# A change to a kernel

A Trainium2 kernel in Tile. Each change is traced through the code before it is run; then its result is given, and at the end why.

## The inputs

From the reference program:

~~~python
D_MODEL = 1024
BATCH = 1
SEQ = 256
DEPTH = 2
CHUNK = 64
D_FF = 4096
LN_EPS = 1e-5
NORM_EPS = 1e-6
H_A = 4
DK_A = 128
DV_A = 128
CONV_K = 4
A_QK = H_A * DK_A
A_V = H_A * DV_A
H_B = 4
D_B = 128
B_PREV = 8
REL_CLIP = 128
B_W = H_B * D_B
H_C = 8
HKV_C = 2
G_C = H_C // HKV_C
D_C = 64
WINDOW = 128
C_PREV = WINDOW // CHUNK
C_Q = H_C * D_C
C_KV = HKV_C * D_C
N_BRANCH = 3
IN_SPLITS = (A_QK, A_QK, A_V, H_A, H_A, A_V, B_W, B_W, B_W, C_Q, C_KV, C_KV)
D_IN = sum(IN_SPLITS)
kernel_name = 'hybrid_chunk_streaming_block'
_drawn_inputs = setup_inputs
def setup_inputs(seed: int = 0) -> dict:
    key = jax.random.key(seed)
    keys = list(jax.random.split(key, 32))
    f32 = jnp.float32
    L, D = DEPTH, D_MODEL
    sub_scale = (8.0 * DEPTH) ** -0.25
    def nrm(shape, scale):
        return jax.random.normal(keys.pop(), shape, f32) * scale
    def gain(shape):
        return 1.0 + nrm(shape, 0.02)
    x = nrm((BATCH, SEQ, D), 1.0)
    ln1_g = gain((L, D))
    ln1_b = nrm((L, D), 0.02)
    w_ff1_in = nrm((L, D, 2 * D_FF), D ** -0.5)
    w_ff1_out = nrm((L, D_FF, D), D_FF ** -0.5 * sub_scale)
    w_in = nrm((L, D, D_IN), D ** -0.5)
    b_in = nrm((L, D_IN), 0.02)
    conv_w = nrm((L, CONV_K, 2 * A_QK + A_V), CONV_K ** -0.5)
    a_log = jnp.log(jax.random.uniform(keys.pop(), (L, H_A), f32, 1.0, 16.0))
    dt = jnp.exp(jax.random.uniform(keys.pop(), (L, H_A), f32, math.log(1e-3), math.log(1e-1)))
    dt_bias = dt + jnp.log(-jnp.expm1(-dt))
    gdn_norm_g = gain((L, DV_A))
    rel_bias = nrm((L, H_B, CHUNK + REL_CLIP), 0.1)
    sinks = nrm((L, H_C), 0.5)
    w_gate = nrm((L, D, N_BRANCH * D), D ** -0.5)
    b_gate = nrm((L, N_BRANCH * D), 0.02)
    w_br_a = nrm((L, A_V, D), A_V ** -0.5 * sub_scale)
    w_br_b = nrm((L, B_W, D), B_W ** -0.5 * sub_scale)
    w_br_c = nrm((L, C_Q, D), C_Q ** -0.5 * sub_scale)
    w_out = nrm((L, D, D), D ** -0.5 * sub_scale)
    ln2_g = gain((L, D))
    ln2_b = nrm((L, D), 0.02)
    w_ff2_in = nrm((L, D, 2 * D_FF), D ** -0.5)
    w_ff2_out = nrm((L, D_FF, D), D_FF ** -0.5 * sub_scale)
    ln3_g = gain((L, D))
    ln3_b = nrm((L, D), 0.02)
    return {'x': x, 'ln1_g': ln1_g, 'ln1_b': ln1_b, 'w_ff1_in': w_ff1_in, 'w_ff1_out': w_ff1_out,
            'w_in': w_in, 'b_in': b_in, 'conv_w': conv_w, 'a_log': a_log, 'dt_bias': dt_bias,
            'gdn_norm_g': gdn_norm_g, 'rel_bias': rel_bias, 'sinks': sinks, 'w_gate': w_gate,
            'b_gate': b_gate, 'w_br_a': w_br_a, 'w_br_b': w_br_b, 'w_br_c': w_br_c, 'w_out': w_out,
            'ln2_g': ln2_g, 'ln2_b': ln2_b, 'w_ff2_in': w_ff2_in, 'w_ff2_out': w_ff2_out,
            'ln3_g': ln3_g, 'ln3_b': ln3_b}
def setup_inputs(seed=0):
    import zlib
    import numpy as np
    out = dict(_drawn_inputs(seed))
    spreads = {}
    factors = {'b_in': 8.0,
     'a_log': 3.836,
     'gdn_norm_g': 41.926,
     'rel_bias': 8.0,
     'sinks': 35.649,
     'b_gate': 8.0,
     'w_br_b': 2.682}
    for name, (base, spread) in spreads.items():
        noise = np.random.default_rng([zlib.crc32(name.encode()), seed]).standard_normal(out[name].shape)
        drawn = base * np.exp(spread * noise) if base else spread * noise
        out[name] = jnp.asarray(drawn.astype(out[name].dtype))
    for name, factor in factors.items():
        out[name] = (out[name] * factor).astype(out[name].dtype)
    return out
~~~

## The kernel

This version passes the check below.

~~~python
import numpy as np
import concourse.bacc as _bacc
import concourse.bass as bass
import concourse.tile as tile
from concourse import mybir
from concourse.bass_utils import run_bass_kernel_spmd
F32 = mybir.dt.float32
F32R = mybir.dt.float32r
AF = mybir.ActivationFunctionType
ALU = mybir.AluOpType
AX = mybir.AxisListType
L = 2
D = 1024
S = 256
DFF = 4096
CH = 64
ALPHA = (2.0 * L) ** 0.25
NG1 = 648
NG2 = 29
NG2P = 14
C_ID, C_SU, C_ON, C_INC, C_STR, C_LV, C_ABS, C_EYE = 0, 128, 256, 512, 576, 640, 768, 1152
NCONST = 1408
P_B2, P_BG, P_CW, P_NG = 0, 29, 53, 101
NPAR = 102
R_AL, R_DT, R_SK, R_B1 = 0, 4, 8, 16
NROW = 16 + NG1
def _constants():
    c = np.zeros((128, NCONST), np.float32)
    p = np.arange(128)
    same = (p[:, None] // CH) == (p[None, :] // CH)
    c[:, C_ID:C_ID + 128] = np.eye(128)
    c[:, C_SU:C_SU + 128] = same & (p[:, None] > p[None, :])
    c[0:64, C_ON:C_ON + 128] = 1.0
    c[64:128, C_ON + 128:C_ON + 256] = 1.0
    i = np.arange(CH)
    c[:, C_INC:C_INC + 64] = i[None, :] >= (p[:, None] % CH)
    c[:, C_STR:C_STR + 64] = i[None, :] > (p[:, None] % CH)
    for n, s in enumerate((16, 32)):
        r, q = p[:, None] % CH, i[None, :]
        m = (r // (2 * s) == q // (2 * s)) & ((r // s) % 2 == 0) & ((q // s) % 2 == 1)
        c[:, C_LV + 64 * n:C_LV + 64 * n + 64] = m
    k0 = np.arange(128)
    k1 = np.arange(256)
    for col, q, k in ((0, p, k0), (128, p + 128, k1)):
        dc = q[:, None] // CH - k[None, :] // CH
        d = np.abs(q[:, None] - k[None, :]).astype(np.float32)
        c[:, C_ABS + col:C_ABS + col + len(k)] = np.where((dc >= 0) & (dc <= 2), d, 1e30)
    c[:, C_EYE:C_EYE + 256] = np.eye(16).reshape(1, 256)
    return c
def _g2_columns():
    r = np.arange(128)
    t = []
    for h in range(4):
        t += [512 + 128 * h + r, 128 * h + r]
    t += [1024 + 128 * h + r for h in range(4)]
    t += [1544 + 128 * h + r for h in range(4)]
    for h in range(4):
        t += [2056 + 128 * h + r, 2568 + 128 * h + r]
    t += [4104 + r]
    for g in range(4):
        t += [3592 + ((r // 64) * 4 + g) * 64 + r % 64]
    return np.concatenate(t)
def _g1_columns():
    return np.concatenate([np.arange(1536, 1544), np.arange(4232, 4360), np.arange(3080, 3592)])
class Ring:
    def __init__(self, nc, pool):
        self.nc = nc
        self.pool = pool
    def tile(self, n=2048):
        return self.pool.tile([128, n], F32, tag="raw", name="raw")
    def half(self, raw, w, tags=("hi", "lo")):
        nc = self.nc
        hi = self.pool.tile([128, w], F32R, tag=tags[0], name="hi")
        lo = self.pool.tile([128, w], F32R, tag=tags[1], name="lo")
        nc.scalar.activation(out=hi, in_=raw, func=AF.Copy)
        nc.vector.tensor_tensor(out=lo, in0=raw, in1=hi.bitcast(F32), op=ALU.subtract)
        return hi, lo
    def chunk(self, src, n=2048, w=1024, tags=None):
        raw = self.tile(n)
        self.last = self.nc.sync.dma_start(out=raw, in_=src)
        return [self.half(raw[:, j * w:j * w + w], w, tags[j] if tags else ("hi", "lo")) for j in range(n // w)]
RING = ("hi", "lo")
EXTRA = (("kd", "vn"), ("oa", "vz"))
OTHER = (("ob0", "ob1"), ("oc0", "oc1"))
NLAST = 6
NFIRST = 3
TAIL = 2
class Build:
    def __init__(self, nc, tc, pool, psum, dram, a):
        self.nc, self.tc, self.pool, self.psum, self.a = nc, tc, pool, psum, a
        self.ring = Ring(nc, pool)
        self.con = pool.tile([128, NCONST], F32, name="con")
        self.nh = pool.tile([128, 16], F32, name="nh")
        nc.vector.memset(self.nh, -0.5)
        self.en = pool.tile([128, 8], F32, name="en")
        nc.vector.memset(self.en, float(np.e))
        self.dram = [dram.tile([128, 512], F32, tag=f"d{i}", name=f"d{i}") for i in range(3)]
        self.ident = self.con[:, C_ID:C_ID + 128]
        self.xh = pool.tile([128, 8, S], F32R, name="xh")
        self.xl = pool.tile([128, 8, S], F32R, name="xl")
        self.xs = [[x[:, k] for k in range(8)] for x in (self.xh, self.xl)]
        self.x = pool.tile([128, 2, D], F32, name="x")
    def tl(self, shape, tag, dt=F32):
        return self.pool.tile(shape, dt, tag=tag, name=tag)
    def ps(self, shape, tag):
        return self.psum.tile(shape, F32, tag=tag, name=tag)
    def split(self, hi, lo, src, scale=1.0):
        nc = self.nc
        nc.scalar.activation(out=hi, in_=src, func=AF.Copy, scale=scale)
        if scale == 1.0:
            nc.vector.tensor_tensor(out=lo, in0=src, in1=hi.bitcast(F32), op=ALU.subtract)
        else:
            nc.vector.scalar_tensor_tensor(out=lo, in0=src, scalar=scale, in1=hi.bitcast(F32), op0=ALU.mult, op1=ALU.subtract)
    def first(self, wi):
        nc = self.nc
        nc.scalar.activation(out=self.tl([128, 16], "pq"), in_=self.nh, func=AF.Silu)
        x0 = self.tl([128, 8, S], "kq")
        raw = [self.ring.tile() for j in range(2)]
        for k in range(8):
            j, c = k // 4, slice(k % 4 * 512, k % 4 * 512 + 512)
            nc.sync.dma_start(out=x0[:, k], in_=self.a["xT"][:, k])
            nc.sync.dma_start(out=raw[j][:, c], in_=wi[j][:, c])
        ps = [self.ps([128, S], "acc") for n in range(4)]
        hl = None
        for k in range(8):
            self.split(self.xh[:, k], self.xl[:, k], x0[:, k])
            if k % 2 == 0:
                hl = [self.tl([128, 2, 4, 128], n, F32R) for n in RING]
            c = slice(k % 4 * 512, k % 4 * 512 + 512)
            self.split(hl[0][:, k % 2], hl[1][:, k % 2], raw[k // 4][:, c].rearrange("p (n c) -> p n c", n=4))
            for n in range(4):
                self.mm3(ps[n], hl[0][:, k % 2, n], hl[1][:, k % 2, n], self.xh[:, k], self.xl[:, k], k == 0, k == 7)
        return ps
    def second(self):
        nc = self.nc
        nc.sync.dma_start(out=self.con, in_=self.a["con"])
        for t in range(2):
            nc.sync.dma_start(out=self.x[:, t], in_=self.a["x"][t * 128:(t + 1) * 128, :])
        self.residual()
    def third(self):
        nc = self.nc
        z = self.tl([128, 512], "sq")
        nc.vector.memset(z, 0.0)
        for i in (1, 2):
            nc.sync.dma_start(out=self.dram[i], in_=z)
    def residual(self):
        for t in range(2):
            self.nc.gpsimd.tensor_scalar(out=self.x[:, t], in0=self.x[:, t], scalar1=ALPHA, scalar2=None, op0=ALU.mult)
    def mm3(self, out, wh, wl, xh, xl, start, stop):
        mm = self.nc.tensor.matmul
        mm(out, wh, xh, start=start, stop=False)
        mm(out, wh, xl, start=False, stop=False)
        mm(out, wl, xh, start=False, stop=stop)
    def wide(self, out, w, xh, xl, nk):
        n = 0
        for hi, lo in w:
            for o in range(0, hi.shape[1], 128):
                ct, k = divmod(n, nk)
                self.mm3(out[:, ct], hi[:, o:o + 128], lo[:, o:o + 128], xh[k], xl[k], k == 0, k == nk - 1)
                n += 1
    def rows(self, acc, t, g, w, start, stop, hs=(0, 1)):
        mm = self.nc.tensor.matmul
        c = slice(t * 128, t * 128 + 128)
        n = acc[0].shape[1]
        for i, (x, y) in enumerate(((g[0], w[0]), (g[0], w[1]), (g[1], w[0]))):
            for h in hs:
                mm(acc[h], x[:, c], y[:, h * n:h * n + n], start=start and i == 0, stop=stop and i == 2)
    def finish(self, acc, gs, ws, scale, gb, last, start=False):
        n = len(ws)
        for t in range(2):
            for i in range(n - TAIL):
                self.rows(acc[t], t, gs[i], ws[i], start and i == 0, False)
            for h in range(2):
                for i in range(n - TAIL, n):
                    self.rows(acc[t], t, gs[i], ws[i], False, i == n - 1, (h,))
            self.norm(t, acc[t], scale, gb, last)
        if not last:
            self.residual()
    def ffn(self, wi, wo, lnp, first, last):
        nc = self.nc
        if not first:
            lng = self.load_ln(lnp)
        acc = None
        g = []
        def gate(gg, gate, up):
            s = self.tl(list(gg.shape), "cv")
            nc.scalar.activation(out=s, in_=gate, func=AF.Silu)
            nc.vector.tensor_tensor(out=gg, in0=s, in1=up, op=ALU.mult)
        n0 = 2 if first else NFIRST
        if first:
            ps = self.first(wi)
            for u in range(2):
                gg = self.tl([128, S], "th")
                gate(gg, ps[2 * u], ps[2 * u + 1])
                t = self.tl([128, 2, S], "g", F32R)
                self.split(t[:, 0], t[:, 1], gg)
                g.append((t[:, 0], t[:, 1]))
        else:
            tags = (OTHER + (RING,) * 4)[:2 * n0]
            ws, ps = [], []
            for u in range(n0):
                ws.append(self.ring.chunk(wi[u], tags=tags[2 * u:2 * u + 2]))
                ps.append(self.ps([128, 2, S], "acc" if u < 2 else "mm"))
                g.append(self.tl([128, 2, S], "g", F32R))
            for t in range(2):
                c = slice(t * 128, t * 128 + 128)
                for u in range(n0):
                    for k in range(8):
                        hi, lo = [w[:, (k % 4) * S:(k % 4) * S + S] for w in ws[u][k // 4]]
                        self.mm3r(ps[u][:, t], self.xs[0][k][:, c], self.xs[1][k][:, c], hi, lo, k == 0, k == 7)
                    gg = self.tl([128, 128], "th")
                    gate(gg, ps[u][:, t, 0:128], ps[u][:, t, 128:256])
                    tp = self.ps([128, 128], "sm")
                    nc.tensor.transpose(tp, gg, self.ident)
                    self.split(g[u][:, 0, c], g[u][:, 1, c], tp)
            g = [(t[:, 0], t[:, 1]) for t in g]
        for u in range(n0, 32):
            w = self.ring.chunk(wi[u])
            if first and u in (6, 8, 10):
                with self.tc.issue_after(self.ring.last.ins):
                    if u == 6:
                        self.second()
                    elif u == 8:
                        self.third()
                    else:
                        lng = self.load_ln(lnp, nc.sync)
            ps = self.ps([128, 2, S], "mm")
            self.wide(ps, w, self.xs[0], self.xs[1], 8)
            gg = self.tl([128, S], "th")
            gate(gg, ps[:, 0], ps[:, 1])
            t = self.tl([128, 2, S], "g", F32R)
            self.split(t[:, 0], t[:, 1], gg)
            g.append((t[:, 0], t[:, 1]))
            j = u // 2 - 1
            if u % 2 == 1 and u >= 3 and 2 * j < 32 - NLAST:
                if acc is None:
                    acc = [[self.ps([128, 512], "acc") for h in range(2)] for t in range(2)]
                for i, w in enumerate(self.ring.chunk(wo[j])):
                    for t in range(2):
                        self.rows(acc[t], t, g[2 * j + i], w, j == 0 and i == 0, False)
        tags = (EXTRA + (RING,) * 4)[:NLAST]
        ws = []
        for n in range(NLAST // 2):
            ws += self.ring.chunk(wo[16 - NLAST // 2 + n], tags=tags[2 * n:2 * n + 2])
        self.finish(acc, g[32 - NLAST:], ws, 0.5, lng, last)
    def mm3r(self, out, xh, xl, wh, wl, start, stop):
        mm = self.nc.tensor.matmul
        mm(out, xh, wh, start=start, stop=False)
        mm(out, xh, wl, start=False, stop=False)
        mm(out, xl, wh, start=False, stop=stop)
    def load_ln(self, lnp, q=None):
        gb = self.tl([128, 2, D], "kq")
        for i in range(2):
            (q or self.nc.gpsimd).dma_start(out=gb[:, i], in_=lnp[i].partition_broadcast(128))
        return gb
    def norm(self, t, acc, scale, gb, last):
        nc = self.nc
        y = self.x[:, t]
        st = self.tl([128, 2, 6], "st")
        hs = [slice(h * 512, h * 512 + 512) for h in range(2)]
        for h, c in enumerate(hs):
            nc.vector.scalar_tensor_tensor(out=y[:, c], in0=acc[h], scalar=scale, in1=y[:, c], op0=ALU.mult, op1=ALU.add)
            nc.vector.bn_stats(out=st[:, h], in_=y[:, c])
        mv = self.tl([128, 2], "mv")
        nc.vector.bn_aggr(out=mv, in_=st)
        ve = self.tl([128, 1], "ve")
        nc.vector.tensor_scalar(out=ve, in0=mv[:, 1:2], scalar1=1e-5, scalar2=None, op0=ALU.add)
        rs = self.tl([128, 1], "rs")
        nc.gpsimd.tensor_tensor(out=rs, in0=ve, in1=self.nh[:, 0:1], op=ALU.pow)
        for h, c in enumerate(hs):
            nc.vector.scalar_tensor_tensor(out=y[:, c], in0=y[:, c], scalar=mv[:, 0:1], in1=gb[:, 0, c], op0=ALU.subtract, op1=ALU.mult)
        for h, c in enumerate(hs):
            nc.vector.scalar_tensor_tensor(out=y[:, c], in0=y[:, c], scalar=rs, in1=gb[:, 1, c], op0=ALU.mult, op1=ALU.add)
            if last:
                nc.sync.dma_start(out=self.a["out"][t * 128:(t + 1) * 128, c], in_=y[:, c])
                continue
            tp = self.ps([128, 4, 128], "sm")
            for k in range(4):
                nc.tensor.transpose(tp[:, k], y[:, h * 512 + k * 128:h * 512 + k * 128 + 128], self.ident)
            k = slice(4 * h, 4 * h + 4)
            q = slice(t * 128, t * 128 + 128)
            self.split(self.xh[:, k, q], self.xl[:, k, q], tp)
    def pow(self, out, in_, n):
        self.nc.gpsimd.tensor_tensor(out=out, in0=in_, in1=self.nh[:, 0:n], op=ALU.pow)
    def diagonal(self, d, i):
        return bass.AP(d.tensor, d.offset + (i // 4) * 64 * 512 + (i % 4) * (16 * 512 + 16), [[64, 8], [512, 16], [1, 16]])
    def exp8(self, out, in_):
        self.nc.gpsimd.tensor_tensor(out=out, in0=self.en.rearrange("p (t h) -> p t h", t=2), in1=in_, op=ALU.pow)
    def mixer(self, l):
        nc, a = self.nc, self.a
        V, A, G, T = nc.vector, nc.scalar, nc.gpsimd, nc.tensor
        tl, ps, ring, con = self.tl, self.ps, self.ring, self.con
        xh, xl = self.xh, self.xl
        par = tl([128, NPAR], "par")
        q0 = nc.sync if l == 0 else G
        q0.dma_start(out=par, in_=a["par"][l])
        row = tl([128, NROW], "row")
        q0.dma_start(out=row, in_=a["row"][l].partition_broadcast(128))
        hbg = tl([128, 24], "hbg")
        V.tensor_scalar(out=hbg, in0=par[:, P_BG:P_BG + 24], scalar1=0.5, scalar2=None, op0=ALU.mult)
        b2 = par[:, P_B2:P_B2 + NG2]
        pg = [[ps([128, 324], "acc") for h in range(2)] for t in range(2)]
        ws = []
        tags = OTHER + (RING,) * 6
        for j in range(4):
            ws += ring.chunk(a["wg1"][l, j], 2 * NG1, NG1, tags[2 * j:2 * j + 2])
        for t, k in [(0, k) for k in range(7)] + [(1, 0), (0, 7)] + [(1, k) for k in range(1, 8)]:
            self.rows(pg[t], t, (xh[:, k], xl[:, k]), ws[k], k == 0, k == 7)
        g1 = tl([128, 2, NG1], "g1")
        for t in range(2):
            for h in range(2):
                w = slice(h * 324, h * 324 + 324)
                V.tensor_tensor(out=g1[:, t, w], in0=pg[t][h], in1=row[:, R_B1 + h * 324:R_B1 + h * 324 + 324], op=ALU.add)
        vb = g1[:, :, 136:648]
        vc = g1[:, :, 8:136]
        be = tl([128, 2, 4], "be")
        V.tensor_scalar(out=be, in0=g1[:, :, 0:4], scalar1=-1.0, scalar2=None, op0=ALU.mult)
        self.exp8(be, be)
        V.tensor_scalar(out=be, in0=be, scalar1=1.0, scalar2=None, op0=ALU.add)
        V.reciprocal(out=be, in_=be)
        xx = tl([128, 2, 4], "xx")
        V.tensor_tensor(out=xx, in0=g1[:, :, 4:8], in1=row[:, R_DT:R_DT + 4].unsqueeze(1).to_broadcast([128, 2, 4]), op=ALU.add)
        ee = tl([128, 2, 4], "ee")
        V.scalar_tensor_tensor(out=ee, in0=xx, scalar=-1.0, in1=xx, op0=ALU.mult, op1=ALU.min)
        self.exp8(ee, ee)
        sd = tl([128, 2, 4], "sd")
        V.tensor_scalar(out=sd, in0=ee, scalar1=2.0, scalar2=None, op0=ALU.add)
        V.reciprocal(out=sd, in_=sd)
        sv = tl([128, 2, 4], "sv")
        V.tensor_tensor(out=sv, in0=ee, in1=sd, op=ALU.mult)
        s2 = tl([128, 2, 4], "s2")
        V.tensor_tensor(out=s2, in0=sv, in1=sv, op=ALU.mult)
        lp = tl([128, 2, 4], "lp")
        V.tensor_scalar(out=lp, in0=s2, scalar1=1.0 / 15, scalar2=None, op0=ALU.mult)
        for n in (13, 11, 9, 7, 5, 3):
            V.scalar_tensor_tensor(out=lp, in0=lp, scalar=1.0 / n, in1=s2, op0=ALU.add, op1=ALU.mult)
        V.scalar_tensor_tensor(out=lp, in0=lp, scalar=1.0, in1=sv, op0=ALU.add, op1=ALU.mult)
        V.tensor_scalar(out=xx, in0=xx, scalar1=0.0, scalar2=None, op0=ALU.max)
        V.scalar_tensor_tensor(out=xx, in0=lp, scalar=2.0, in1=xx, op0=ALU.mult, op1=ALU.add)
        ea = tl([128, 4], "ea")
        G.tensor_tensor(out=ea, in0=self.en[:, 0:4], in1=row[:, R_AL:R_AL + 4], op=ALU.pow)
        gt = tl([128, 2, 4], "gt")
        V.scalar_tensor_tensor(out=gt, in0=xx, scalar=-1.0, in1=ea.unsqueeze(1).to_broadcast([128, 2, 4]), op0=ALU.mult, op1=ALU.mult)
        g8 = gt.rearrange("p t h -> p (t h)")
        def m64(c0):
            return con[:, c0:c0 + 64].unsqueeze(1).to_broadcast([128, 8, 64])
        gm = tl([128, 8, 64], "gm")
        V.tensor_tensor(out=gm, in0=g8.unsqueeze(2).to_broadcast([128, 8, 64]), in1=m64(C_INC), op=ALU.mult)
        pd = ps([128, 8, 64], "acc")
        T.matmul(pd, con[:, C_SU:C_SU + 128], gm, start=True, stop=True)
        de = tl([128, 8, 64], "dec")
        A.activation(out=de, in_=pd, func=AF.Exp)
        di = tl([128, 8, 64], "dec")
        V.tensor_tensor(out=di, in0=de, in1=m64(C_INC), op=ALU.mult)
        V.tensor_tensor(out=de, in0=de, in1=m64(C_STR), op=ALU.mult)
        psx = ps([128, 8], "acc")
        T.matmul(psx, con[:, C_SU:C_SU + 128], g8, start=True, stop=True)
        sfx = tl([128, 8], "sfx")
        A.activation(out=sfx, in_=psx, func=AF.Exp)
        eg = []
        egl = tl([128, 4, 4], "egl")
        for cc in range(2):
            pe = ps([128, 8, 64], "acc")
            T.matmul(pe, con[:, C_ON + 128 * cc:C_ON + 128 * cc + 128], gm, start=True, stop=True)
            e = tl([128, 2, 4, 64], "eg")
            A.activation(out=e, in_=pe.rearrange("p (t h) i -> p t h i", t=2), func=AF.Exp)
            eg.append(e)
            V.tensor_copy(out=egl.rearrange("p (t c) h -> p t c h", c=2)[:, :, cc], in_=e[:, :, :, 63])
        def proj(j):
            w = ring.chunk(a["wg2"][l, j])
            pj = ps([128, 2, S], "mm")
            self.wide(pj, w, self.xs[0], self.xs[1], 8)
            return pj
        def conv(pj, j, outs):
            for i in range(2):
                cin = tl([128, 3 + S], "cin")
                G.memset(cin[:, 0:3], 0.0)
                A.activation(out=cin[:, 3:], in_=pj[:, i], func=AF.Identity, bias=b2[:, 2 * j + i:2 * j + i + 1])
                cv = tl([128, S], "cv")
                w = par[:, P_CW + 4 * (2 * j + i):P_CW + 4 * (2 * j + i) + 4]
                A.activation(out=cv, in_=cin[:, 3:3 + S], func=AF.Copy, scale=w[:, 3:4])
                for q in (2, 1, 0):
                    V.scalar_tensor_tensor(out=cv, in0=cin[:, q:q + S], scalar=w[:, q:q + 1], in1=cv, op0=ALU.mult, op1=ALU.add)
                th = tl([128, S], "th")
                A.activation(out=th, in_=cv, func=AF.Tanh, scale=0.5)
                outs[i](th, cv)
        def put_kq(h, s):
            def put(th, cv):
                v = [x.rearrange("p (t c i) -> p t c i", t=2, c=2) for x in (th, cv)]
                for cc in range(2):
                    V.scalar_tensor_tensor(out=kq[:, h, :, cc, s ^ cc], in0=v[0][:, :, cc], scalar=1.0, in1=v[1][:, :, cc], op0=ALU.add, op1=ALU.mult)
            return put
        def put_v(vt, h):
            def put(th, cv):
                V.scalar_tensor_tensor(out=vt[:, h], in0=th, scalar=1.0, in1=cv, op0=ALU.add, op1=ALU.mult)
            return put
        def silu2(j):
            pj = proj(j)
            z2 = self.z2
            for i in range(2):
                zz = tl([128, S], "cv")
                A.activation(out=zz, in_=pj[:, i], func=AF.Identity, bias=b2[:, 2 * j + i:2 * j + i + 1])
                th = tl([128, S], "th")
                A.activation(out=th, in_=zz, func=AF.Tanh, scale=0.5)
                V.scalar_tensor_tensor(out=z2[:, 2 * (j - 6) + i], in0=th, scalar=1.0, in1=zz, op0=ALU.add, op1=ALU.mult)
        tt = (slice(0, 128), slice(128, 384))
        def softmax(s, sink):
            nm = tl([128, 2], "nm")
            sm = tl([128, 2], "sum")
            rs = tl([128, 2], "rsum")
            for t in range(2):
                V.tensor_reduce(out=nm[:, t:t + 1], in_=s[:, tt[t]], axis=AX.X, op=ALU.max, negate=True)
            if sink is not None:
                V.tensor_scalar(out=nm, in0=nm, scalar1=sink[1], scalar2=None, op0=ALU.min)
            for t in range(2):
                A.activation(out=s[:, tt[t]], in_=s[:, tt[t]], func=AF.Exp, bias=nm[:, t:t + 1], accum_out=sm[:, t:t + 1])
            if sink is not None:
                es = tl([128, 2], "es")
                A.activation(out=es, in_=nm, func=AF.Exp, bias=sink[0])
                V.tensor_tensor(out=sm, in0=sm, in1=es, op=ALU.add)
            V.reciprocal(out=rs, in_=sm)
            for t in range(2):
                V.tensor_scalar(out=s[:, tt[t]], in0=s[:, tt[t]], scalar1=rs[:, t:t + 1], scalar2=None, op0=ALU.mult)
            pt = ps([128, 3, 128], "sm")
            for i in range(3):
                T.transpose(pt[:, i], s[:, i * 128:i * 128 + 128], self.ident)
            pT = tl([128, 3, 128], "pT")
            A.activation(out=pT, in_=pt, func=AF.Copy)
            return pT.rearrange("p c i -> p (c i)")
        def scores(q, k):
            sc = ps([128, 384], "sm")
            T.matmul(sc[:, 0:128], q[:, 0:128], k[:, 0:128], start=True, stop=True)
            T.matmul(sc[:, 128:384], q[:, 128:256], k, start=True, stop=True)
            return sc
        def values(po, v, pT):
            T.matmul(po, v(0), pT[:, 0:256], start=True, stop=False, skip_group_check=True)
            T.matmul(po[:, 128:256], v(1), pT[:, 256:384], start=False, stop=True, skip_group_check=True)
        def keep(outs, n, po):
            if n % 2 == 0:
                outs.append(tl([128, 2, 2, S], outs[0] + str(n // 2), F32R))
            o = outs[-1][:, n % 2]
            self.split(o[:, 0], o[:, 1], po)
        def kept(outs):
            return [(o[:, i, 0], o[:, i, 1]) for o in outs[1:] for i in range(2)]
        obb, oc = ["ob"], ["oc"]
        def head_b(h):
            pj = proj(8 + h)
            qk = tl([128, 2, S], "qk")
            for i in range(2):
                A.activation(out=qk[:, i], in_=pj[:, i], func=AF.Identity, bias=b2[:, 16 + 2 * h + i:17 + 2 * h + i])
            s = tl([128, 384], "s")
            (q0 if h == 0 else G).dma_start(out=s, in_=a["rb"][l, h])
            sc = scores(qk[:, 0], qk[:, 1])
            V.scalar_tensor_tensor(out=s, in0=sc, scalar=128.0 ** -0.5, in1=s, op0=ALU.mult, op1=ALU.add)
            G.memset(s[0:64, 64:128], -1e30)
            G.memset(s[0:64, 320:384], -1e30)
            pT = softmax(s, None)
            po = ps([128, S], "sm")
            values(po, lambda t: vb[:, t, h * 128:h * 128 + 128], pT)
            keep(obb, h, po)
        kc = tl([128, S], "kc")
        nsk = tl([128, 8], "nsk")
        V.tensor_scalar(out=nsk, in0=row[:, R_SK:R_SK + 8], scalar1=-1.0, scalar2=None, op0=ALU.mult)
        def group_c(g, qc):
            pTs = []
            for kv in range(2):
                hd = kv * 4 + g
                r = slice(kv * 64, kv * 64 + 64)
                sc = scores(qc[r], kc[r])
                s = tl([128, 384], "s")
                V.scalar_tensor_tensor(out=s, in0=con[:, C_ABS:C_ABS + 384], scalar=-(2.0 ** -(hd + 1)), in1=sc, op0=ALU.mult, op1=ALU.add)
                pTs.append(softmax(s, (row[:, R_SK + hd:R_SK + hd + 1], nsk[:, hd:hd + 1])))
            po = ps([128, S], "sm")
            for j in range(2):
                for kv in range(2):
                    r = slice(kv * 64, kv * 64 + 64)
                    T.matmul(po[r, 128 * j:], vc[:, j, r], pTs[kv][:, 256 * j:256 + 128 * j], start=j == 0, stop=j == 1, skip_group_check=True)
            keep(oc, g, po)
        def proj_c(j):
            pj = proj(j) if j < 14 else None
            if j == 14:
                w = ring.chunk(a["wg2l"][l], 1024)
                pj = ps([128, 2, S], "mm")
                self.wide(pj, w, self.xs[0], self.xs[1], 8)
            qk = tl([128, 2, S], "qk")
            for i in range(1 if j == 14 else 2):
                n = 2 * j + i
                if n == 24:
                    A.activation(out=kc, in_=pj[:, 0], func=AF.Identity, bias=b2[:, 24:25])
                else:
                    V.tensor_scalar(out=qk[:, i], in0=pj[:, i], scalar1=b2[:, n:n + 1], scalar2=0.125, op0=ALU.add, op1=ALU.mult)
                    group_c(n - 25, qk[:, i])
        tg = {}
        def gates(b, j):
            w = ring.chunk(a["wgt"][l, b, j])
            pj = ps([128, 2, S], "mm")
            self.wide(pj, w, self.xs[0], self.xs[1], 8)
            t = tl([128, 2, S], "g")
            for q in range(2):
                ct = 8 * b + 2 * j + q
                A.activation(out=t[:, q], in_=pj[:, q], func=AF.Tanh, scale=0.5, bias=hbg[:, ct:ct + 1])
            tg[b, j] = t
        def branch(b, o):
            for j in range(2):
                for i, w in enumerate(ring.chunk(a["wbr"][l, b, j])):
                    pj = ps([128, 2, S], "mm")
                    self.wide(pj, [w], [x[0] for x in o], [x[1] for x in o], 4)
                    t = tg[b, 2 * j + i]
                    V.scalar_tensor_tensor(out=t, in0=t, scalar=1.0, in1=pj, op0=ALU.add, op1=ALU.mult)
                    if b != 1:
                        m = tg[1, 2 * j + i]
                        V.tensor_tensor(out=m, in0=m, in1=t, op=ALU.add)
        kq = tl([128, 4, 2, 2, 2, 64], "kq")
        pq = tl([128, 16], "pq")
        conv(proj(0), 0, [put_kq(0, 0), put_kq(0, 1)])
        gates(1, 0)
        head_b(0)
        conv(proj(1), 1, [put_kq(1, 0), put_kq(1, 1)])
        gates(1, 1)
        proj_c(12)
        conv(proj(2), 2, [put_kq(2, 0), put_kq(2, 1)])
        gates(1, 2)
        head_b(1)
        conv(proj(3), 3, [put_kq(3, 0), put_kq(3, 1)])
        gates(1, 3)
        kd = tl([128, 2, 4, 128], "kd")
        jk = tl([128, 128], "th")
        for c in range(4):
            t, cc = c // 2, c % 2
            r = slice(cc * 64, cc * 64 + 64)
            tp = ps([128, 4, 128], "acc")
            for h in range(4):
                T.transpose(tp[:, h], kq[:, h, t, cc].rearrange("p s i -> p (s i)"), self.ident)
            for h in range(4):
                A.activation(out=jk, in_=tp[:, h], func=AF.Square, accum_out=pq[:, c * 4 + h:c * 4 + h + 1])
            V.tensor_tensor(out=kd[r, t], in0=tp[r], in1=sfx[r, 4 * t:4 * t + 4].unsqueeze(2).to_broadcast([64, 4, 128]), op=ALU.mult)
        t16 = tl([128, 2, 2, 4], "t16")
        pqv = pq.rearrange("p (t c h) -> p t c h", t=2, c=2)
        for rr in range(2):
            r = slice(rr * 64, rr * 64 + 64)
            for s in range(2):
                V.tensor_scalar(out=t16[r, s], in0=pqv[r, :, rr ^ s], scalar1=4e-6, scalar2=None, op0=ALU.add)
        t16 = t16.rearrange("p s t h -> p (s t h)")
        r16 = tl([128, 16], "r16")
        self.pow(r16, t16, 16)
        be8 = be.rearrange("p t h -> p (t h)")
        cf = tl([128, 8], "cf")
        V.tensor_tensor(out=cf, in0=be8, in1=r16[:, 0:8], op=ALU.mult)
        V.tensor_tensor(out=cf, in0=cf, in1=r16[:, 0:8], op=ALU.mult)
        vs = tl([128, 8], "vs")
        V.scalar_tensor_tensor(out=vs, in0=t16[:, 0:8], scalar=0.5, in1=r16[:, 0:8], op0=ALU.mult, op1=ALU.mult)
        rq = tl([128, 8], "rq")
        V.tensor_scalar(out=rq, in0=r16[:, 8:16], scalar1=128.0 ** -0.5, scalar2=None, op0=ALU.mult)
        dc = de
        V.tensor_tensor(out=dc, in0=de, in1=cf.unsqueeze(2).to_broadcast([128, 8, 64]), op=ALU.mult)
        nn = tl([128, 8, 64], "nn")
        for t in range(2):
            pgr = ps([128, 4, 2, 64], "acc")
            for h in range(4):
                for cc in range(2):
                    T.matmul(pgr[cc * 64:cc * 64 + 64, h], kq[:, h, t, cc, cc], kq[:, h, t, cc], start=True, stop=True)
            m = slice(4 * t, 4 * t + 4)
            for cc in range(2):
                r = slice(cc * 64, cc * 64 + 64)
                V.tensor_tensor(out=di[r, m], in0=pgr[r, :, 1 - cc], in1=di[r, m], op=ALU.mult)
                V.tensor_tensor(out=nn[r, m], in0=pgr[r, :, cc], in1=dc[r, m], op=ALU.mult)
        for cc in range(2):
            for s in range(2):
                kv = kq[:, :, :, cc, s]
                G.tensor_tensor(out=kv, in0=kv, in1=eg[cc].rearrange("p t h i -> p h t i"), op=ALU.mult)
        vt = tl([128, 4, S], "vz")
        conv(proj(4), 4, [put_v(vt, 0), put_v(vt, 1)])
        gates(2, 0)
        conv(proj(5), 5, [put_v(vt, 2), put_v(vt, 3)])
        gates(2, 1)
        vn = tl([128, 2, 4, 128], "vn")
        for t in range(2):
            tp = ps([128, 4, 128], "acc")
            for h in range(4):
                T.transpose(tp[:, h], vt[:, h, t * 128:t * 128 + 128], self.ident)
            V.tensor_tensor(out=vn[:, t], in0=tp, in1=vs[:, 4 * t:4 * t + 4].unsqueeze(2).to_broadcast([128, 4, 128]), op=ALU.mult)
        def lv(n):
            o = tl([128, 8, 64], "lev")
            G.tensor_tensor(out=o, in0=nn, in1=m64(C_LV + 64 * n), op=ALU.mult)
            return o
        def blocks(lhsT, rhs):
            p = ps([128, 8, 64], "acc")
            for m in range(8):
                for cc in range(2):
                    r = slice(cc * 64, cc * 64 + 64)
                    T.matmul(p[r, m], lhsT[r, m], rhs[r, m], start=True, stop=True)
            return p
        d = self.dram
        G.dma_start(out=d[0], in_=nn.rearrange("p m i -> p (m i)"))
        nb = tl([64, 16, 16], "nb")
        qs = (nc.sync, G)
        for i in range(8):
            qs[i % 2].dma_start(out=nb[i * 8:i * 8 + 8], in_=self.diagonal(d[0], i))
        xb = tl([64, 16, 16], "xb")
        A.activation(out=xb.rearrange("p r c -> p (r c)"), in_=con[0:64, C_EYE:C_EYE + 256], func=AF.Copy)
        for k in range(15, 0, -1):
            w = 16 - k
            tb = tl([64, 16, 16], "tb")
            V.tensor_tensor(out=tb[:, 0:k, 0:w], in0=nb[:, 0:k, k:k + 1].to_broadcast([64, k, w]), in1=xb[:, k:k + 1, k:16].to_broadcast([64, k, w]), op=ALU.mult)
            V.tensor_tensor(out=xb[:, 0:k, k:16], in0=xb[:, 0:k, k:16], in1=tb[:, 0:k, 0:w], op=ALU.subtract)
        xt = tl([64, 16, 16], "nb")
        V.tensor_copy(out=xt, in_=xb.rearrange("p r c -> p c r"))
        inv = []
        for x, y in ((xb, d[1]), (xt, d[2])):
            for i in range(8):
                qs[i % 2].dma_start(out=self.diagonal(y, i), in_=x[i * 8:i * 8 + 8])
            u = tl([128, 8, 64], "sq")
            G.dma_start(out=u.rearrange("p m i -> p (m i)"), in_=y)
            inv.append(u)
        uc, tc_ = inv
        for n in range(2):
            p2 = blocks(lv(n), tc_)
            pc = tl([128, 8, 64], "eg")
            A.activation(out=pc, in_=p2, func=AF.Copy)
            pu = blocks(pc, uc)
            if n == 0:
                pt = blocks(uc, pc)
                V.tensor_tensor(out=tc_, in0=tc_, in1=pt, op=ALU.subtract)
            V.tensor_tensor(out=uc, in0=uc, in1=pu, op=ALU.subtract)
        ob = tl([128, 2, 4, 128], "oa")
        st = tl([128, 4, 128], "eg")
        for c in range(4):
            t, cc = c // 2, c % 2
            kr = slice(cc * 64, cc * 64 + 64)
            qr = slice(64 - cc * 64, 128 - cc * 64)
            for gr in range(2):
                hs = slice(2 * gr, 2 * gr + 2)
                ms = slice(4 * t + 2 * gr, 4 * t + 2 * gr + 2)
                po = ps([128, 2, 128], "acc")
                if c > 0:
                    for i in range(2):
                        h = 2 * gr + i
                        T.matmul(po[:, i], kq[:, h, t, cc], st[:, h], start=i == 0, stop=False, skip_group_check=True)
                    V.tensor_tensor(out=vn[kr, t, hs], in0=vn[kr, t, hs], in1=po[kr], op=ALU.subtract)
                pz = ps([128, 2, 128], "acc")
                for i in range(2):
                    T.matmul(pz[kr, i], uc[kr, 4 * t + 2 * gr + i], vn[kr, t, 2 * gr + i], start=True, stop=True)
                vv = tl([128, 2, 128], "vv")
                V.tensor_tensor(out=vv[kr], in0=pz[kr], in1=cf[kr, ms].unsqueeze(2).to_broadcast([64, 2, 128]), op=ALU.mult)
                if c < 3:
                    pS = ps([128, 2, 128], "acc")
                    for i in range(2):
                        T.matmul(pS[:, i], kd[kr, t, 2 * gr + i], vv[kr, i], start=True, stop=True)
                    if c == 0:
                        V.tensor_copy(out=st[:, hs], in_=pS)
                    else:
                        V.tensor_tensor(out=st[:, hs], in0=st[:, hs], in1=egl[:, c, hs].unsqueeze(2).to_broadcast([128, 2, 128]), op=ALU.mult)
                        V.tensor_tensor(out=st[:, hs], in0=st[:, hs], in1=pS, op=ALU.add)
                for i in range(2):
                    T.matmul(po[qr, i], di[kr, 4 * t + 2 * gr + i], vv[kr, i], start=c == 0, stop=True, skip_group_check=True)
                V.tensor_tensor(out=ob[qr, t, hs], in0=po[qr], in1=rq[qr, ms].unsqueeze(2).to_broadcast([64, 2, 128]), op=ALU.mult)
        z2 = self.z2 = tl([128, 4, S], "vz")
        proj_c(13)
        gates(2, 2)
        head_b(2)
        gates(2, 3)
        proj_c(14)
        gates(0, 0)
        head_b(3)
        gates(0, 1)
        silu2(6)
        gates(0, 2)
        silu2(7)
        gates(0, 3)
        hng = tl([128, 1], "hng")
        V.tensor_scalar(out=hng, in0=par[:, P_NG:P_NG + 1], scalar1=0.5, scalar2=None, op0=ALU.mult)
        oa = tl([128, 2, 4, S], "kq", F32R)
        ss = tl([128, 8], "ss")
        for t in range(2):
            jk = tl([128, 128], "th")
            for h in range(4):
                A.activation(out=jk, in_=ob[:, t, h], func=AF.Square, accum_out=ss[:, 4 * t + h:4 * t + h + 1])
            m = slice(4 * t, 4 * t + 4)
            V.tensor_scalar(out=ss[:, m], in0=ss[:, m], scalar1=1.0 / 128, scalar2=1e-6, op0=ALU.mult, op1=ALU.add)
            rr = tl([128, 4], "rr")
            self.pow(rr, ss[:, m], 4)
            V.tensor_tensor(out=ob[:, t], in0=ob[:, t], in1=rr.unsqueeze(2).to_broadcast([128, 4, 128]), op=ALU.mult)
            tp = ps([128, 4, 2, 64], "acc")
            for h in range(4):
                T.transpose(tp[:, h].rearrange("p c i -> p (c i)"), ob[:, t, h], self.ident)
            og = tl([128, 4, 128], "gm")
            for cc in range(2):
                V.scalar_tensor_tensor(out=og[:, :, cc * 64:cc * 64 + 64], in0=tp[:, :, 1 - cc], scalar=hng,
                                       in1=z2[:, :, t * 128 + cc * 64:t * 128 + cc * 64 + 64], op0=ALU.mult, op1=ALU.mult)
            c = slice(t * 128, t * 128 + 128)
            self.split(oa[:, 0, :, c], oa[:, 1, :, c], og)
        branch(1, kept(obb))
        branch(2, kept(oc))
        branch(0, [(oa[:, 0, h], oa[:, 1, h]) for h in range(4)])
        mh = []
        for j in range(4):
            for q in range(2):
                m = tl([128, 2, S], "g", F32R)
                self.split(m[:, 0], m[:, 1], tg[1, j][:, q], 0.5)
                mh.append((m[:, 0], m[:, 1]))
        gb = self.load_ln(a["ln"][l, 1])
        acc = [[ps([128, 512], "acc") for h in range(2)] for t in range(2)]
        ws = []
        tags = (RING,) * (8 - NLAST) + EXTRA + (RING,) * 4
        for j in range(4):
            ws += ring.chunk(a["wout"][l, j], tags=tags[2 * j:2 * j + 2])
        for k in range(8 - NLAST):
            for t in range(2):
                self.rows(acc[t], t, mh[k], ws[k], k == 0, False)
        self.finish(acc, mh[8 - NLAST:], ws[8 - NLAST:], 1.0, gb, False)
BUFS = dict(raw=3, hi=5, lo=5, g=12, dec=2, eg=2, cin=2, cv=2, th=2, sq=2, s=2, pT=2, qk=2, vv=2, lev=1,
            st=2, mv=2, ve=2, rs=2, nm=4, sum=4, rsum=4, es=4)
class Pool:
    def __init__(self, pool, bufs):
        self.pool, self.bufs = pool, bufs
    def tile(self, shape, dt, tag=None, name=None):
        tag = tag or name
        return self.pool.tile(shape, dt, tag=tag, name=name, bufs=self.bufs.get(tag, 1))
def emit(tc, nc, a):
    with tc.tile_pool(name="sb", bufs=1) as sb, tc.tile_pool(name="ps", bufs=1, space=bass.MemoryType.PSUM) as pp, \
            tc.tile_pool(name="dr", bufs=1, space=bass.MemoryType.DRAM) as dr:
        b = Build(nc, tc, Pool(sb, BUFS), Pool(pp, dict(acc=4, mm=2, sm=2)), dr, a)
        for l in range(L):
            b.ffn(a["w1i"][l], a["w1o"][l], a["ln"][l, 0], l == 0, False)
            b.mixer(l)
            b.ffn(a["w2i"][l], a["w2o"][l], a["ln"][l, 2], False, l == L - 1)
def _layout(v):
    f = {k: np.asarray(x, dtype=None) for k, x in v.items()}
    c = np.ascontiguousarray
    o = {}
    o["con"] = _constants()
    x = f["x"].reshape(S, D)
    o["x"] = c(x)
    o["xT"] = c(x.reshape(S, 8, 128).transpose(2, 1, 0))
    for n in (1, 2):
        w = f[f"w_ff{n}_in"].reshape(L, 8, 128, 2, 32, 128)
        wi = c(w.transpose(0, 4, 2, 3, 1, 5)).reshape(L, 32, 128, 2048)
        wf = c(w.transpose(0, 4, 2, 1, 3, 5)).reshape(L, 32, 128, 2048)
        for l in range(L):
            if n == 2 or l > 0:
                wi[l, :NFIRST] = wf[l, :NFIRST]
            else:
                wi[0, :2] = wf[0, :2].reshape(2, 128, 2, 4, 256).transpose(2, 1, 3, 0, 4).reshape(2, 128, 2048)
        o[f"w{n}i"] = wi
        w = f[f"w_ff{n}_out"].reshape(L, 16, 2, 128, D)
        o[f"w{n}o"] = c(w.transpose(0, 1, 3, 2, 4)).reshape(L, 16, 128, 2048)
    c2, c1 = _g2_columns(), _g1_columns()
    w = f["w_in"][:, :, c2].reshape(L, 8, 128, NG2, 128).transpose(0, 3, 2, 1, 4)
    o["wg2"] = c(w[:, :28].reshape(L, NG2P, 2, 128, 1024).transpose(0, 1, 3, 2, 4)).reshape(L, NG2P, 128, 2048)
    o["wg2l"] = c(w[:, 28]).reshape(L, 128, 1024)
    w = f["w_in"][:, :, c1].reshape(L, 4, 2, 128, NG1)
    o["wg1"] = c(w.transpose(0, 1, 3, 2, 4)).reshape(L, 4, 128, 2 * NG1)
    w = f["w_gate"].reshape(L, 8, 128, 3, 4, 2, 128)
    o["wgt"] = c(w.transpose(0, 3, 4, 2, 5, 1, 6)).reshape(L, 3, 4, 128, 2048)
    wc = f["w_br_c"].reshape(L, 2, 4, 64, D).transpose(0, 2, 1, 3, 4).reshape(L, 512, D)
    w = np.stack([f["w_br_a"], f["w_br_b"], wc], 1).reshape(L, 3, 4, 128, 2, 4, 128)
    o["wbr"] = c(w.transpose(0, 1, 4, 3, 5, 2, 6)).reshape(L, 3, 2, 128, 2048)
    w = f["w_out"].reshape(L, 4, 2, 128, D)
    o["wout"] = c(w.transpose(0, 1, 3, 2, 4)).reshape(L, 4, 128, 2048)
    par = np.concatenate([
        f["b_in"][:, c2].reshape(L, NG2, 128).transpose(0, 2, 1),
        f["b_gate"].reshape(L, 24, 128).transpose(0, 2, 1),
        f["conv_w"][:, :, np.concatenate([c2[:1024], c2[1024:1536]])].reshape(L, 4, 12, 128).transpose(0, 3, 2, 1).reshape(L, 128, 48),
        f["gdn_norm_g"].reshape(L, 128, 1)], 2)
    o["par"] = c(par)
    o["row"] = c(np.concatenate([f["a_log"], f["dt_bias"], f["sinks"], f["b_in"][:, c1]], 1))
    p = np.arange(128)
    idx = np.concatenate([np.clip(p[:, None] - np.arange(128)[None, :], -63, 128) + 63,
                          np.clip(p[:, None] + 128 - np.arange(256)[None, :], -63, 128) + 63], 1)
    o["rb"] = c(f["rel_bias"][:, :, idx])
    o["ln"] = c(np.stack([np.stack([f[f"ln{n}_g"], f[f"ln{n}_b"]], 1) for n in (1, 2, 3)], 1))
    return o
def kernel(**inputs):
    arrays = _layout(inputs)
    nc = _bacc.Bacc("TRN2", target_bir_lowering=False, num_devices=1)
    a = {k: nc.dram_tensor(k, v.shape, F32, kind="ExternalInput").ap() for k, v in arrays.items()}
    a["out"] = nc.dram_tensor("out", (S, D), F32, kind="ExternalOutput").ap()
    with tile.TileContext(nc, schedule_with_timeline_sim=True) as tc:
        emit(tc, nc, a)
    r = run_bass_kernel_spmd(nc, [arrays], core_ids=[0])
    return r.results[0]["out"].reshape(1, S, D)
~~~

## The check

Each version is built for the chip and then run in the instruction-level simulator with its race detector on. The run must end, and the outputs must be finite and agree with the reference within bounds. A version can fail by a data race, a semaphore race, a deadlock, NaN or inf, wrong values, a read of memory that it has not written, or a refusal by the build. The simulator fills memory that was never written with NaN and refuses most reads of bytes that still belong to an earlier tile. Tile gives a tile its slot at its first write; tiles of one tag take their slots in the order in which the code first writes them, while other ready work may be reordered; a deadlock over slots is found when the kernel is built.

## Change 1, to the kernel above

~~~diff
--- before.py
+++ after.py
@@ -82,7 +82,7 @@
 RING = ("hi", "lo")
 EXTRA = (("kd", "vn"), ("oa", "vz"))
 OTHER = (("ob0", "ob1"), ("oc0", "oc1"))
-NLAST = 6
+NLAST = 8
 NFIRST = 3
 TAIL = 2
 class Build:
~~~

### Trace

1. The diff has one hunk: `NLAST = 6` becomes `NLAST = 8`. It reaches `ffn` (the `wo` loop bound, the slice `tags = (EXTRA + (RING,) * 4)[:NLAST]`, the final chunks, `g[32 - NLAST:]`) and `mixer` (the `wout` tags, the loop `range(8 - NLAST)`, the slices given to `finish`). Tags touched are kd, vn, oa, vz, hi, lo, raw, g and the PSUM tag acc. No shape changes.

2. `ffn` coverage. The guard `2 * j < 32 - NLAST` becomes 2j < 24. First trip: u=3, j=0, g[0] and g[1]. Middle: u=15, j=6, g[12], g[13]. Last: u=25, j=11, g[22], g[23]. At u=27, j=12 gives 24 < 24, false. The final loop runs n=0..3 and loads `wo[16 - 4 + n]`, which is 12..15, paired with g[24..31]. All 32 halves are used once. In the g tag, 8 held tiles fit in 12 slots.

3. `ffn` tags. `EXTRA + (RING,) * 4` has six entries, so the slice to 8 still yields six. At n=3, `tags[6:8]` is `()`. Does `tags[j]` then raise an index error? The line `tags[j] if tags else ("hi", "lo")` treats an empty tuple as false, so the pair falls to hi and lo. No exception follows.

4. Slots. ws[0], ws[1] take kd/vn and oa/vz; ws[2..7] want six hi and six lo, with `hi=5, lo=5`. Could that deadlock? ws[7] needs ws[2] released, and ws[2] is last read by the t=1 rows, which the code writes after the t=0 tail that reads ws[7]. In `ffn`, however, acc[1] is already open, and rows t=1, i=0..2 depend only on acc[1], g[24..26] and ws[0..2]. They are ready and may be ordered ahead of the t=0 matmuls on ws[7]; then ws[2] frees. The unchanged `wg1` load has the same demand: `OTHER + (RING,) * 6`, six ring pairs on five slots, with (0,7) written before (1,2). The waits form no cycle.

5. `ffn` accumulation flags. The first `wo` chunk passes `j == 0 and i == 0` as start, so each of the four acc banks is opened at j=0. `finish` then continues with start false and stops at i=7. This path is sound.

6. `mixer` tags. `(RING,) * 0 + EXTRA + (RING,) * 4` is six entries; j=3 again gets the empty slice and falls to RING. Six ring pairs on five slots, closed as in step 4, with one difference: acc[1] is first written at t=1, i=0. Its predecessors in acc are the acc[0] tiles, first written at t=0, i=0, so ws[7] does not block it.

7. `mixer` accumulation flags. Before, `for k in range(8 - NLAST)` ran k=0,1 and passed `k == 0` as start, which opened the banks. Now `range(0)` runs no trip. Who opens the four new acc banks? The call is `self.finish(acc, mh[8 - NLAST:], ws[8 - NLAST:], 1.0, gb, False)`; the sixth argument is `last`, and `start=False` keeps its default. Inside, `start and i == 0` is False for i=0, and the tail passes False outright. `rows` forms `start=start and i == 0`, False. So no matmul into any of these four banks carries start.

8. The consequence. The Trainium skill's page on PSUM says a matmul without first_mm adds where has_written is set and overwrites where it is clear, and that a new use of a bank does not clear the bits. The acc slots last held po, pz and pS of the recurrence and the two `tp` tiles of 4*2*64 = 512 fp32 columns written by fp32 transposes, the last of which in each tile leaves the bits of its own columns set. Four slots hold whole banks, and nothing zeroes them. At t=0, i=0, the product mh[0] x ws[0] is therefore added to left-over values in the columns whose bits are set. `norm` then adds this to the residual with scale 1.0 and normalises. Left-over head outputs are finite and of ordinary size, so the mixer output of both layers is off.

9. Weighing. The missing start is certain on every schedule and reaches the output. Slot pressure is possible trouble but closes on reordering. The stale addend is finite, so the forecast is wrong values; a simulator or builder check that refuses the unopened accumulation, or counts it as reading another tile's bytes, is the lesser possibility.

Verdict before the run: it gives wrong values (chance of passing: 4 in 100).

### Result

The version read memory that it had not written, or went out of bounds.

~~~text
RuntimeError: Attempt to read data for psum tensor acc_6037 (id: 159) accessed memory that's potentially conflicting with
  - acc_4586 (line 718, 
~~~

## Trying a fix

Step 7 found this fault. The message, cut after "line 718, ", names psum tensor acc_6037 (id: 159), likely a mixer accumulator that no matmul starts, against the earlier acc_4586, likely the slot's former tile. The mixer's `finish` call must supply the start that its empty loop no longer gives.

~~~diff
--- before.py
+++ after.py
@@ -708,5 +708,5 @@
             for t in range(2):
                 self.rows(acc[t], t, mh[k], ws[k], k == 0, False)
-        self.finish(acc, mh[8 - NLAST:], ws[8 - NLAST:], 1.0, gb, False)
+        self.finish(acc, mh[8 - NLAST:], ws[8 - NLAST:], 1.0, gb, False, start=NLAST == 8)
 BUFS = dict(raw=3, hi=5, lo=5, g=12, dec=2, eg=2, cin=2, cv=2, th=2, sq=2, s=2, pT=2, qk=2, vv=2, lev=1,
             st=2, mv=2, ve=2, rs=2, nm=4, sum=4, rsum=4, es=4)
~~~

With `start` true, `rows` at i=0 starts both halves of each t before any accumulating matmul; n - TAIL is 6, so i=0 lies in the first loop, and i=7 still stops. The `ffn` calls keep start false because their banks open at j=0. The flag adds no tile. Six ring pairs on five slots remain the risk, along with a fault that the first message hid, but t=1 rows can run early and free `ws[2]`. A pass is likely. Chance of passing: 88 in 100.

The patched version passed the check.

The run confirms that starting the four banks in the mixer's `finish` call cures the fault. The six ring pairs on five slots did not deadlock in this build. It does not show which mixer call the message's pair came from, and the patched version was not run on a chip. `NLAST = 8` stays, nothing is given up, and no added order or other place to mend appears: `ffn` opens its banks at j=0.

## Why change 1 failed

The check's own rule decides: most reads of bytes that still belong to an earlier tile are refused, and an accumulating matmul may read its destination. With `NLAST = 6`, the trip k=0 started all four banks.

A chip would be harmed too, though this was not run. By the Trainium skill's PSUM page, a matmul without `first_mm` accumulates where an earlier matmul or fp32 transpose set the bit, so stale values would enter.

The trace in hindsight. Step 7 found the missing start correctly; step 9 went wrong in ranking its outcome. It called the refusal "the lesser possibility" and chose finite wrong values. The check refuses the read itself, before any output is compared.

Step 8 states the last holders of the `acc` slots more firmly than the code allows. The last four `acc` tiles written before the projection are `po` and `pz` of c=3, gr=1, and the two `tp` tiles, but which slot each took is not pinned, so whether a `pS` tile was the last in some slot is open.

Step 4's comparison with the `wg1` load holds: `(1, 0)` there reads `ws[0]`, which is in an `OTHER` pair, and the row that frees `ws[2]`, `(1, 2)`, is written after `(0, 7)`. The run supports the conclusion about slots, since the patched version keeps `NLAST = 8` and passed. It shows no second fault.

To carry over. When a constant splits an accumulation between a loop and a closing helper, check that a matmul with start true survives at the new value. If none does, and nothing else such as a memset to zero has written the new tile, the first accumulate into a reused PSUM slot reads the earlier tile's bytes where has_written is set, which this simulator refuses before values are compared.
